# A change to a kernel

A Trainium2 kernel in raw Bass. Each change is traced through the code before it is run; then its result is given, and at the end why.

## The inputs

From the reference program:

~~~python
D_MODEL = 1024
BATCH = 1
SEQ = 2048
DEPTH = 2
GRID_W = 64
CTX_LEN = 256
N_EVEN = (DEPTH + 1) // 2
N_ODD = DEPTH // 2
MLA_HEADS = 8
MLA_Q_LORA = 256
MLA_KV_LORA = 128
MLA_NOPE = 64
MLA_ROPE = 32
MLA_V = 64
MLA_WIDTH = MLA_HEADS * MLA_V
ML_HEADS = 4
ML_WIDTH = D_MODEL // 2
ML_HEAD_DIM = ML_WIDTH // ML_HEADS
ML_CONV = 3
ML_CHUNK = 128
AB_IN = MLA_Q_LORA + MLA_KV_LORA + MLA_ROPE + MLA_WIDTH + 2 * ML_WIDTH
AB_MIX = MLA_WIDTH + ML_WIDTH
NA_HEADS = 8
NA_HEAD_DIM = 64
NA_WIDTH = NA_HEADS * NA_HEAD_DIM
WIN_R = 8
WIN_C = 16
GQA_HEADS = 8
GQA_KV_HEADS = 2
GQA_HEAD_DIM = 64
GQA_WIDTH = GQA_HEADS * GQA_HEAD_DIM
GQA_KV_WIDTH = GQA_KV_HEADS * GQA_HEAD_DIM
CD_IN = 4 * NA_WIDTH + GQA_WIDTH + 2 * GQA_KV_WIDTH + GQA_WIDTH
CD_MIX = NA_WIDTH + GQA_WIDTH
Q_BLOCK = 128
ROPE_BASE = 10000.0
EPS = 1e-6
kernel_name = 'hybrid_mla_mlstm_natten_gqa_dit'
~~~

The reference program's inputs, by name, type and shape:

~~~text
x: float32 [1, 2048, 1024]
c: float32 [1, 1024]
ctx: float32 [1, 256, 1024]
c_ctx: float32 [1024]
w_mod: float32 [2, 1024, 3072]
b_mod: float32 [2, 3072]
g_norm: float32 [2, 1024]
ab_w_in: float32 [1, 1024, 1952]
ab_w_out: float32 [1, 1024, 1024]
mla_g_q: float32 [1, 256]
mla_w_uq: float32 [1, 256, 768]
mla_g_kv: float32 [1, 128]
mla_w_ukv: float32 [1, 128, 1024]
ml_conv_w: float32 [1, 3, 512]
ml_conv_b: float32 [1, 512]
ml_w_q: float32 [1, 4, 128, 128]
ml_w_k: float32 [1, 4, 128, 128]
ml_w_v: float32 [1, 4, 128, 128]
ml_w_gate: float32 [1, 2, 1536, 8]
ml_b_gate: float32 [1, 2, 8]
ml_g_head: float32 [1, 512]
ml_skip: float32 [1, 512]
cd_w_in: float32 [1, 1024, 3328]
cd_w_out: float32 [1, 1024, 1024]
na_rpb: float32 [1, 8, 15, 31]
gqa_g_q: float32 [1, 64]
gqa_g_k: float32 [1, 64]
g_final: float32 [1024]
~~~

## The kernel

This version passes the check below. Parts that the changes do not touch are left out, as marked.

~~~python
from contextlib import ExitStack
import numpy as np
import concourse.bass as bass
from concourse import mybir
F32 = mybir.dt.float32
BF16 = mybir.dt.bfloat16
F32R = mybir.dt.float32r
ALU = mybir.AluOpType
ACT = mybir.ActivationFunctionType
AX = mybir.AxisListType
P = 128
D = 1024
KD = D // P
SEQ = 2048
CTX = 256
T = SEQ + CTX
CH = 256
NLAT = SEQ // CH
# ... lines 19 to 21 left out
TILES = T // P
HEADS = 8
MLA_Q, MLA_KV, NOPE, ROPE, VD = 256, 128, 64, 32, 64
MLA_D = NOPE + ROPE
ML_HEADS, ML_D, ML_W = 4, 128, 512
AB_IN = MLA_Q + MLA_KV + ROPE + HEADS * VD + 2 * ML_W
NA_W, GQA_W, KV_HEADS = 512, 512, 2
KV_W = KV_HEADS * 64
CD_IN = 4 * NA_W + 2 * GQA_W + 2 * KV_W
# ... lines 31 to 33 left out
class Scope:
    def __init__(self, nc, stack, stage):
        self.nc, self.stack, self.stage, self.sems = nc, stack, stage, []
        stack.callback(self.clear)
    def sb(self, name, shape, dt=F32):
        return self.stack.enter_context(self.nc.sbuf_tensor(f"{self.stage}_{name}", shape, dt))
    def ps(self, name, shape, dt=F32):
        return self.stack.enter_context(self.nc.psum_tensor(f"{self.stage}_{name}", shape, dt))
    def sem(self, name):
        self.sems.append(self.nc.alloc_semaphore(name=f"{self.stage}_{name}"))
        return self.sems[-1]
    def clear(self):
        if self.sems:
            self.nc.clear_and_free_semaphores(self.sems)
            self.nc.all_engine_barrier()
def loop_address(eng, value):
    held = eng.snap(value)
    eng.to_reg(held * 4)
    return held
# ... lines 53 to 57 left out
def reduced(x):
    return x.bitcast(F32R)
def modulation(nc, d):
    with ExitStack() as stack:
# ... lines 62 to 67 left out
        acc = s.ps("acc", [2, 6, 512])
        cond_in, silu_done, bias_in = s.sem("cond_in"), s.sem("silu_done"), s.sem("bias_in")
        w_in = [s.sem(f"w_in{k}") for k in range(4)]
# ... lines 71 to 73 left out
        def _(sp):
# ... lines 75 to 81 left out
            with sp.Fori(0, 2) as l:
                used = [sp.snap(l * KD + k - 3 if k >= 4 else l * (k + 5)) for k in range(KD)]
                for k in range(KD):
                    sp.wait_ge(w_used, used[k])
                    sp.dma_start(w[:, k % 4, :],
                                 d["w_mod"][bass.ds(l, 1), k * P:(k + 1) * P, :].rearrange("a p n -> p (a n)")
                                 ).then_inc(w_in[k % 4], 16)
# ... lines 89 to 93 left out
        def _(pe):
            pe.wait_ge(silu_done, 1)
            with pe.Fori(0, 2) as l:
                for k in range(KD):
                    pe.wait_ge(w_in[k % 4], l * 32 + 16 * (k // 4 + 1))
                    if k == 0:
                        pe.wait_ge(acc_free, l)
                    for n in range(6):
                        mm = nc.tensor.matmul(acc[:, n, :], act[:, k, :], w[:, k % 4, n * 512:(n + 1) * 512],
                                              start=k == 0, stop=k == KD - 1)
                    mm.then_inc(w_used, 1)
        @block.vector
        def _(v):
            v.wait_ge(bias_in, 64)
            for l in range(2):
                v.wait_ge(w_used, KD * (l + 1))
                nc.vector.tensor_tensor(out=out[:, l, :], in0=acc[:].rearrange("c a n -> c (a n)"), in1=bias[:, l, :],
                                        op=ALU.add).then_inc(acc_free, 1)
        @block.gpsimd
        def _(g):
            for l in range(2):
# ... lines 115 to 128 stand in the diff
        half = s.sb("half", [P, 2])
        stage = {"v": s.sb("stage_v", [P, 2, 1024]), "a": s.sb("stage_a", [P, 2, 1024])}
        vec = s.sb("vec", [P, 2, 2, KD])
        gn = s.sb("gn", [P, KD])
        gain = s.sb("gain", [P, NCH, KD])
# ... lines 134 to 140 stand in the diff
        trans_done, trans_free = s.sem("trans_done"), s.sem("trans_free")
        acc_done = {k: s.sem(f"acc_done_{k}") for k in "va"}
        acc_free = {k: s.sem(f"acc_free_{k}") for k in "va"}
        stored = {k: [s.sem(f"stored_{k}{j}") for j in range(2)] for k in "va"}
        groups_of = {False: lat_groups, True: ctx_groups}
        per = {k: sum(g[3] for g in lat_groups if g[0] == k) for k in "va"}
        sets = {k: sum(g[0] == k for g in lat_groups) for k in "va"}
        def numbered(n):
            count, group, found = {"v": 0, "a": 0}, {"v": 0, "a": 0}, []
            for g in groups_of[isinstance(n, int) and n == NLAT]:
                found.append((group[g[0]], count[g[0]], g))
                count[g[0]] += g[3]
                group[g[0]] += 1
            return found
        middle = len(lat_groups) // 2
# ... lines 156 to 162 stand in the diff
            for c in range(2):
                for what in range(2):
# ... lines 165 to 181 stand in the diff
                    sp.wait_ge(acc_free[lane], value)
                    st = stage[lane][:, q % 2, :]
                    if kind == "f":
                        sp.dma_start(dst[:, bass.ds(at, CH)].rearrange("(j p) t -> p j t", p=P),
                                     st[:, 0:count * CH].rearrange("p (j t) -> p j t", t=CH)
                                     ).then_inc(stored[lane][q % 2], 16)
                    else:
                        sp.dma_start(dst[bass.ds(at, CH), :].rearrange("(a p) n -> p a n", p=P),
                                     st[:, 0:2 * cols].rearrange("p (a n) -> p a n", a=2)
                                     ).then_inc(stored[lane][q % 2], 16)
            over_chunks(sp, chunk)
            for k in "va":
                for j in range(2):
                    sp.wait_ge(stored[k][j], 8 * (NLAT * sets[k] + sum(g[0] == k for g in ctx_groups)))
        @block.tensor
        def _(pe):
            pe.sem_inc(acc_free["v"], 2)
            pe.sem_inc(acc_free["a"], 2)
            pe.sem_inc(trans_free, 2)
            def transposes(n, u):
                pe.wait_ge(xn_done, n * 2 + 2)
                for q in range(4):
                    pe.wait_ge(trans_free, n * 4 + q + 1)
                    for kk in range(2):
# ... lines 206 to 212 stand in the diff
                    for i in range(count):
                        pe.wait_ge(acc_free[lane], n * per[lane] + first + i + 1)
# ... lines 215 to 230 stand in the diff
                else:
                    products(n, u, groups[:middle])
                    transposes(n + 1, 1 - u)
# ... lines 234 to 240 stand in the diff
                if of != lane:
                    continue
                eng.wait_ge(stored[lane][q % 2], n * (8 * sets[lane]) + 16 * (q // 2))
                wide = {"f": CH, "t": cols, "tt": 2 * cols}[kind]
                for i in range(count):
                    eng.wait_ge(acc_done[lane], n * per[lane] + first + i + 1)
                    move(stage[lane][:, q % 2, i * wide:(i + 1) * wide], acc[lane][:, (first + i) % 2, 0:wide]
                         ).then_inc(acc_free[lane], 1)
        @block.scalar
        def _(a):
# ... lines 251 to 261 stand in the diff
                groups = numbered(n)
                if isinstance(n, int):
                    leave(a, "a", n, groups, silu)
                else:
                    leave(a, "a", n, groups[:middle], silu)
                    modulate(n + 1, 1 - u)
                    leave(a, "a", n, groups[middle:], silu)
            a.wait_ge(gain_done, NCH)
            a.wait_ge(shift_done, NCH)
            modulate(0, 0)
            over_chunks(a, chunk)
        @block.vector
        def _(v):
# ... lines 275 to 287 stand in the diff
                if isinstance(n, int):
                    leave(v, "v", n, groups, nc.vector.tensor_copy)
# ... lines 290 to 296 stand in the diff
                nc.vector.tensor_scalar(vec[:, 1, c, :], vec[:, 1, c, :], 1.0, None, ALU.add).then_inc(gain_a, 1)
            v.wait_ge(gain_a, 2)
            for n in range(NCH):
                c = n // NLAT
                nc.vector.tensor_tensor(out=gain[:, n, :], in0=vec[:, 1, c, :], in1=gn[:], op=ALU.mult
# ... lines 302 to 327 stand in the diff
        wuq = s.sb("wuq", [P, 2, HEADS * MLA_D])
        wuk, wuv = s.sb("wuk", [P, HEADS * NOPE]), s.sb("wuv", [P, HEADS * VD])
        cos, sin = s.sb("cos", [MLA_D, T]), s.sb("sin", [MLA_D, T])
        cosk, sink = s.sb("cosk", [ROPE, T]), s.sb("sink", [ROPE, T])
# ... lines 332 to 347 left out
        acc = s.ps("acc", [P, 2, 512])
# ... lines 349 to 356 left out
        stored = [s.sem(f"stored{u}") for u in range(2)]
        STORES = 5
        block = stack.enter_context(nc.Block())
        @block.sync
        def _(sp):
            def load(n, u):
                at = n * CH
                if not isinstance(n, int):
                    at = sp.snap(at)
                sp.dma_start(c[:, u, :, :], d["p0"][0:384, bass.ds(at, CH)].rearrange("(j p) t -> p j t", p=P)
                             ).then_inc(c_in[u], 16)
                sp.dma_start(kr[:, u, :], d["p0"][384:384 + ROPE, bass.ds(at, CH)]).then_inc(c_in[u], 16)
            def chunk(n, u):
                free, at = n * STORES * 8 + u * STORES * 8, n * CH
                values = [n * 8 + 8, n + 1, n * 14 + 16]
                if not isinstance(n, int):
                    free, at, values = sp.snap(free), loop_address(sp, at), [sp.snap(x) for x in values]
                    sp.wait_ge(stored[1 - u], free)
# ... lines 375 to 401 left out
            for to, name in ((cos, "mla_cos"), (sin, "mla_sin"), (turn, "mla_turn")):
                sp.dma_start(to[:], d[name]).then_inc(const_in, 16)
# ... lines 404 to 410 left out
        def _(pe):
# ... lines 412 to 425 left out
            def chunk(n, u):
                pe.wait_ge(cn_done, n * 3 + 3)
                for h in range(HEADS):
                    pe.wait_ge(left, n * 14 + h + 1)
                    for k in range(2):
                        mm = nc.tensor.matmul(acc[0:MLA_D, h % 2, 0:CH], wuq[:, k, h * MLA_D:(h + 1) * MLA_D],
                                              cn[:, u, k, :], start=k == 0, stop=k == 1)
                    mm.then_inc(acc_done, 1)
# ... lines 434 to 475 left out
        def _(v):
# ... lines 477 to 480 left out
            def scale(n, u):
# ... lines 482 to 484 left out
                for j in range(3):
                    nc.vector.scalar_tensor_tensor(out=cn[:, u, j, :], in0=c[:, u, j, :], scalar=g[:, j:j + 1],
                                                   in1=inv[:, u, (j // 2) * CH:(j // 2) * CH + CH], op0=ALU.mult,
                                                   op1=ALU.mult).then_inc(cn_done, 1)
            def chunk(n, u):
                for h in range(HEADS):
                    v.wait_ge(rot_done, n * 8 + h + 1)
                    nc.vector.tensor_tensor(out=qr[:, u, h, :], in0=rot[0:MLA_D, h % 2, 0:CH],
                                            in1=sin[:, bass.ds(n * CH, CH)], op=ALU.mult).then_inc(turned, 1)
                    nc.vector.tensor_tensor(out=qc[:, u, h, :], in0=qs[:, u, h, :], in1=cos[:, bass.ds(n * CH, CH)],
                                            op=ALU.mult).then_inc(kept, 1)
# ... lines 496 to 501 left out
                nc.vector.tensor_tensor(out=krot[:, u, :], in0=rotk[0:ROPE, 0:CH], in1=sink[:, bass.ds(n * CH, CH)],
                                        op=ALU.mult).then_inc(turnedk, 1)
                nc.vector.tensor_tensor(out=kc[:, u, :], in0=kr[:, u, :], in1=cosk[:, bass.ds(n * CH, CH)],
                                        op=ALU.mult).then_inc(keptk, 1)
# ... lines 506 to 526 left out
def attention(nc, d, name, dim, q_src, k_src, v_src, gate_src, mix, with_ctx):
    with ExitStack() as stack:
        s = Scope(nc, stack, name)
# ... lines 530 to 533 left out
        steps = [(c, j) for c, (_, _, keys) in enumerate(q_chunks) for j in keys]
        pieces = [(t, j * 512, min(512, T - j * 512)) for t in range(SEQ // P) for j in range(5)]
        if with_ctx:
            pieces += [(t, SEQ, CTX) for t in range(SEQ // P, TILES)]
        NS, NP, NQ, QT = len(steps), len(pieces), len(q_chunks), heads_q // P
        scale = float(dim) ** -0.5
        NEGS = 2 if with_ctx else 1
# ... lines 541 to 547 stand in the diff
            carried.setdefault(carriers[i * len(carriers) // NP], []).append(i)
        stacked = 2 * dim <= P
        SPLITS = 6
        SKIP = -NS % (RS // 2)
# ... lines 552 to 557 left out
        k_raw, q_raw, v_raw = s.sb("k_raw", [dim, T]), s.sb("q_raw", [dim + 1, heads_q]), s.sb("v_raw", [P, TILES, VD])
# ... lines 559 to 561 left out
        ident = s.sb("ident", [P, P])
        prob = s.sb("prob", [P, RP, 512])
        prob_high, prob_low = s.sb("prob_high", [P, RS, 512]), s.sb("prob_low", [P, RS, 512])
        part = s.sb("part", [P, 2, NP])
        neg = s.sb("neg", [P, 2, QT])
        row = s.sb("row", [QT, 2, P])
        gate = s.sb("gate", [VD, 2, 512])
        inv, share, out = s.sb("inv", [VD, 512]), s.sb("share", [VD, 512]), s.sb("out", [VD, 2, 512])
        first = s.ps("first", [P, 2, 512])
        score = s.ps("score", [P, 2, 512])
        acc = s.ps("acc", [P, 2, 512])
        turned = s.ps("turned", [QT, 512])
        made, ident_in = s.sem("made"), s.sem("ident_in")
        qkv_in = [s.sem(f"qkv_in{u}") for u in range(2)]
        gate_in = [s.sem(f"gate_in{u}") for u in range(2)]
        stored = [s.sem(f"stored{u}") for u in range(2)]
# ... lines 578 to 585 left out
        def over_heads(eng, body):
            body(0, 0, True, True)
            with eng.Fori(0, HEADS // 2 - 1) as i:
                body(i * 2 + 1, 1, False, True)
                body(i * 2 + 2, 0, False, True)
            body(HEADS - 1, 1, False, False)
# ... lines 592 to 598 stand in the diff
                    sp.wait_ge(kb_done, wait[1])
                sp.dma_start(k_raw[:], k_src[bass.ds(h, 1), :, :].rearrange("a r t -> (a r) t")
# ... lines 601 to 640 stand in the diff
            for b in range(2):
                sp.wait_ge(stored[b], 16 * HEADS * NQ // 2)
        @block.tensor
        def _(pe):
# ... lines 645 to 647 left out
            def find(h, u, i):
                t, col, wide = pieces[i]
                pe.wait_ge(first_free, h * NP + i + 1)
                nc.tensor.matmul(first[:, i % 2, 0:wide], qb[:, t * P:(t + 1) * P], kb[:, col:col + wide],
                                 start=True, stop=True).then_inc(first_done, 1)
            def turn(h, u):
                pe.wait_ge(neg_done, h * NEGS + NEGS)
                pe.wait_ge(row_done, h)
                nc.tensor.transpose(turned[:, 0:P], neg[:, u, :], ident[:]).then_inc(turn_done, 1)
            def scores(h, u, g):
                c, j = steps[g]
                col, wide, _ = q_chunks[c]
# ... lines 660 to 663 left out
                for i, (ks, qs, rows) in enumerate(products):
                    mm = nc.tensor.matmul(score[:, n % 2, 0:wide], reduced(ks[0:rows, u, j * P:(j + 1) * P]),
                                          reduced(qs[0:rows, u, col:col + wide]), start=i == 0, stop=i == len(products) - 1)
                mm.then_inc(score_done, 1)
            def values(h, u, g):
                c, j = steps[g]
                col, wide, keys = q_chunks[c]
# ... lines 671 to 674 left out
                to = acc[:, (u * NQ + c) % 2, 0:wide]
                nc.tensor.matmul(to, reduced(v_high[:, u, j, :]), reduced(prob_high[:, n, 0:wide]),
                                 start=j == keys[0], stop=False)
                nc.tensor.matmul(to, reduced(v_rest[:, u, j, :]), reduced(prob_high[:, n, 0:wide]), start=False, stop=False)
                nc.tensor.matmul(to, reduced(v_high[:, u, j, :]), reduced(prob_low[:, n, 0:wide]),
# ... lines 680 to 701 left out
            pe.wait_ge(ident_in, 16)
# ... lines 703 to 709 left out
        def _(a):
# ... lines 711 to 714 left out
            def again(h, u):
                a.wait_ge(split_done, h * SPLITS + 1)
                nc.scalar.copy(reduced(k_high[dim:2 * dim, u, :]), k_high[0:dim, u, :]).then_inc(again_done, 1)
                a.wait_ge(split_done, h * SPLITS + 4)
                nc.scalar.copy(reduced(q_rest[0:dim, u, :]), q_high[0:dim, u, :]).then_inc(again_done, 1)
            def part_high(h, u, g, is_first):
                wide = q_chunks[steps[g][0]][1]
# ... lines 722 to 725 left out
                nc.scalar.copy(reduced(prob_high[:, slot(u, g), 0:wide]), prob[:, n % RP, 0:wide]).then_inc(high_done, 1)
            def head(h, u, is_first, more):
                a.wait_ge(row_in[u], h * 8 - u * 8 + 16)
                nc.scalar.copy(reduced(q_max[dim:dim + 1, u, :]), q_raw[dim:dim + 1, :]).then_inc(row_set, 1)
                for g in range(NS):
                    wide = q_chunks[steps[g][0]][1]
# ... lines 732 to 750 left out
        def _(g_):
            def head(h, u, is_first, more):
                for g in range(NS):
                    wide = q_chunks[steps[g][0]][1]
                    n = u * NS + g
                    g_.wait_ge(high_done, h * NS + g + 1)
                    nc.gpsimd.tensor_tensor(out=reduced(prob_low[:, slot(u, g), 0:wide]), in0=prob[:, n % RP, 0:wide],
                                            in1=prob_high[:, slot(u, g), 0:wide], op=ALU.subtract).then_inc(low_done, 1)
            over_heads(g_, head)
        @block.vector
        def _(v):
            def round_to(to, source):
                return nc.vector.tensor_copy(reduced(to), source)
            def split(h, u, i):
# ... lines 765 to 780 left out
                ins.then_inc(split_done, 1)
            def reduce(h, u, i):
                wide = pieces[i][2]
                v.wait_ge(first_done, h * NP + i + 1)
                nc.vector.tensor_reduce(part[:, u, i:i + 1], first[:, i % 2, 0:wide], AX.X, ALU.max).then_inc(first_free, 1)
# ... lines 786 to 853 left out
        gate = s.sb("gate", [P, 2, D])
        gf = s.sb("gf", [P, D])
        ssq, ms, rstd, half = (s.sb(n, [P, 2, 2]) for n in ("ssq", "ms", "rstd", "half"))
        acc = s.ps("acc", [P, 2, D])
        w_in, gate_in, half_done = s.sem("w_in"), s.sem("gate_in"), s.sem("half_done")
        m_in = [s.sem(f"m_in{u}") for u in range(2)]
        stored = [s.sem(f"stored{u}") for u in range(2)]
# ... lines 861 to 875 left out
            def load(at, u):
                sp.dma_start(m[:, u, :, :], mix[:, bass.ds(at, CH)].rearrange("(k p) t -> p k t", p=P)).then_inc(m_in[u], 16)
                sp.dma_start(x[:, u, :, :], x_src[bass.ds(at, CH), :].rearrange("(a p) n -> p a n", p=P)).then_inc(m_in[u], 16)
# ... lines 879 to 945 left out
def gqa_qkv(nc, d):
    with ExitStack() as stack:
        s = Scope(nc, stack, "gqa")
        NT = 5
# ... lines 950 to 960 left out
        stored = [s.sem(f"stored{u}") for u in range(2)]
# ... lines 962 to 964 left out
        STORES = 7
        LOADS = 3
# ... lines 967 to 969 left out
            def load(at, u):
                q_at = SEQ - CH if isinstance(at, int) and at == SEQ else at
                sp.dma_start(c[:, u, 0:4, :], d["gq"][:, bass.ds(q_at, CH)].rearrange("(j p) t -> p j t", p=P)
                             ).then_inc(c_in[u], 16)
                sp.dma_start(c[:, u, 4, :], d["gk"][:, bass.ds(at, CH)]).then_inc(c_in[u], 16)
                sp.dma_start(vt[:, u, :, :], d["gv"][bass.ds(at, CH), :].rearrange("(a p) n -> p a n", p=P)
                             ).then_inc(c_in[u], 16)
# ... lines 977 to 1067 left out
NA_TILES = WIN_R * GRID_W // P + 1
# ... lines 1069 to 1071 left out
BIAS_W = 128
MASKED = -1e30
def na_window(t):
    last = SEQ // P - NA_TILES
# ... lines 1076 to 1079 left out
def neighbourhood(nc, d):
    with ExitStack() as stack:
        s = Scope(nc, stack, "na")
        NU = SEQ // P
        q, k = s.sb("q", [64, 2, SEQ]), s.sb("k", [64, 2, T])
        v_ = s.sb("v", [P, 2, TILES, P])
        gate, out = s.sb("gate", [64, 2, SEQ]), s.sb("out", [64, 2, SEQ])
        ident, zeros = s.sb("ident", [P, P]), s.sb("zeros", [P, HEADS * 19 * BIAS_W // P])
# ... lines 1088 to 1096 left out
        trans = s.ps("trans", [P, 2, 512])
        acc = s.ps("acc", [P, 2, 512])
        made, zeros_out, table_out, const_in = s.sem("made"), s.sem("zeros_out"), s.sem("table_out"), s.sem("const_in")
        head_in = [s.sem(f"head_in{u}") for u in range(2)]
        stored = [s.sem(f"stored{u}") for u in range(2)]
# ... lines 1102 to 1106 left out
        LOADS = 6
# ... lines 1108 to 1120 left out
            def load(h, u):
                sp.dma_start(k[:, u, :], d["nak"][bass.ds(h * 64, 64), :]).then_inc(head_in[u], 16)
                sp.dma_start(q[:, u, :], d["naq"][bass.ds(h * 64, 64), 0:SEQ]).then_inc(head_in[u], 16)
                sp.dma_start(v_[:, u, :, 0:64], d["nav"][:, bass.ds(h * 64, 64)].rearrange("(j p) n -> p j n", p=P)
                             ).then_inc(head_in[u], 16)
                sp.dma_start(gate[:, u, :], d["gate_na"][bass.ds(h * 64, 64), 0:SEQ]).then_inc(head_in[u], 16)
                table = d["na_table"]
                for b in range(2):
                    source = bass.AP(tensor=table.tensor, offset=table.offset + h * (19 * BIAS_W) + (1 - b) * BIAS_W,
                                     ap=[[1, GRID_W], [BIAS_W, NA_DIFFS], [1, GRID_W]])
                    sp.dma_start(raw[b * GRID_W:(b + 1) * GRID_W, u, :, :], source).then_inc(head_in[u], 16)
# ... lines 1132 to 1286 left out
def mlstm_chunks(nc, d, s, gi, gf):
    H = ML_HEADS
    R = GATE_ROWS
# ... lines 1290 to 1299 left out
    acc = s.ps("acc", [P, 2, 512])
# ... lines 1301 to 1306 left out
    stored = [s.sem(f"stored{u}") for u in range(2)]
# ... lines 1308 to 1441 left out
def mlstm_scans(nc, d, s, gi, gf):
    R = GATE_ROWS
# ... lines 1444 to 1447 left out
    ident = s.sb("ident", [P, P])
    cols = s.sb("cols", [P, 2, TILES, R])
# ... lines 1450 to 1554 left out
def mlstm_recurrence(nc, d):
    with ExitStack() as stack:
        s = Scope(nc, stack, "mlr")
        H, R = ML_HEADS, GATE_ROWS
# ... lines 1559 to 1565 left out
        cols = s.sb("cols", [P, 2 * TILES * R])
# ... lines 1567 to 1572 left out
        stored = [[s.sem(f"stored{dr}{u}") for u in range(2)] for dr in range(2)]
# ... lines 1574 to 1606 left out
            def load(dr, u, tile, start):
                into = loaded[dr][u]
                sp.dma_start(rows[:, dr, u, :], d["ml_rows"][dr, bass.ds(tile, 1), :].rearrange("o n -> (o n)")
                             .partition_broadcast(P)).then_inc(into, 16)
                sp.dma_start(kt[:, dr, u, :], d["lk"][bass.ds(tile, 1)].rearrange("o p n -> (o p) n")).then_inc(into, 16)
                sp.dma_start(qt[:, dr, u, :], d["lq"][bass.ds(tile, 1)].rearrange("o p n -> (o p) n")).then_inc(into, 16)
                sp.dma_start(ktok[:, dr, u, :], d["ltok"][0, bass.ds(start, P), :]).then_inc(into, 16)
                sp.dma_start(vt[:, dr, u, :, 0:P], by_head(d["ltok"][1, bass.ds(start, P), :])).then_inc(into, 16)
            def store(at, done, u):
                for dr in range(2):
                    sp.wait_ge(h_made[dr], done)
                    sp.dma_start(d["hd"][dr, bass.ds(at, 1)].rearrange("o p n -> (o p) n"), hd[:, dr, u, :]
                                 ).then_inc(stored[dr][u], 16)
# ... lines 1620 to 1737 left out
def mlstm_output(nc, d):
    with ExitStack() as stack:
# ... lines 1740 to 1742 left out
        h, centred, square, root, rstd, normed, skipped = (s.sb(n, [P, 2, ML_W]) for n in (
            "h", "centred", "square", "root", "rstd", "normed", "skipped"))
# ... lines 1745 to 1750 left out
        stored = [s.sem(f"stored{u}") for u in range(2)]
# ... lines 1752 to 1755 left out
        def _(sp):
# ... lines 1757 to 1772 left out
            def store(n, u):
                at, done = n * CH, n + 3
                if not isinstance(n, int):
                    at, done = loop_address(sp, at), sp.snap(done)
                sp.wait_ge(out_made, done)
                for a in range(2):
                    sp.dma_start(d["mix0"][512:, bass.ds(at, CH)][:, a * P:(a + 1) * P].rearrange("(h p) l -> p h l", p=P),
                                 out[:, u, a, :].rearrange("p (h l) -> p h l", h=H)).then_inc(stored[u], 16)
# ... lines 1781 to 1798 left out
        def _(v):
            def chunk(n, u):
# ... lines 1801 to 1806 left out
                nc.vector.tensor_tensor(out=centred[:], in0=h[:], in1=mu[:], op=ALU.subtract).then_inc(centred_made, 1)
                v.wait_ge(root_made, n + 1)
                nc.vector.reciprocal(rstd[:], root[:]).then_inc(rstd_made, 1)
                v.wait_ge(rstd_made, n + 1)
                v.wait_ge(added, n * H)
                nc.vector.tensor_tensor(out=normed[:], in0=centred[:], in1=rstd[:], op=ALU.mult).then_inc(normed_made, 1)
# ... lines 1813 to 1815 left out
                for k in range(H):
                    head = slice(k * P, (k + 1) * P)
                    nc.vector.scalar_tensor_tensor(out=out[:, u, :, head], in0=normed[:, :, head], scalar=gain[:, k:k + 1],
                                                   in1=skipped[:, :, head], op0=ALU.mult, op1=ALU.add).then_inc(added, 1)
# ... lines 1820 to 1827 left out
        def _(a):
            def chunk(n, u):
                a.wait_ge(loaded[u], n * 48 - u * 48 + 96)
                a.wait_ge(added, n * H)
                for k in range(H):
                    head = slice(k * P, (k + 1) * P)
                    ins = nc.scalar.activation(skipped[:, :, head], xc[:, u, :, head], ACT.Copy, scale=skip[:, k:k + 1])
                ins.then_inc(skip_made, 1)
# ... lines 1836 to 1845 left out
        def _(pe):
            def chunk(n, u):
                for x, total, ready, free, done in ((h, mu, h_made, centred_made, mu_done),
                                                    (square, var, square_made, root_made, var_done)):
                    pe.wait_ge(ready, n + 1)
                    pe.wait_ge(free, n)
                    for a in range(2):
                        mm = nc.tensor.matmul(total[:, a, :], mean[:], x[:, a, :], start=True, stop=True)
                    mm.then_inc(done, 1)
# ... lines 1855 to 1864 left out
def shape_constants():
    def rotary(rows, first, dim):
# ... lines 1867 to 1872 left out
        for base in range(first, rows, dim):
# ... lines 1874 to 1882 left out
    c = {"ident": np.eye(P, dtype=np.float32)}
# ... lines 1884 to 1887 left out
    for t in (0, 1, 2, SEQ // P - 2, SEQ // P - 1):
        first, var = na_window(t)
        assert first - t == NA_OFFSETS[var]
        for b in range(2):
            row = 2 * t + b
            top = min(max(row - WIN_R // 2, 0), ROWS - WIN_R)
            for j in range(NA_TILES):
                for a in range(2):
                    if top <= 2 * (first + j) + a < top + WIN_R:
                        for col in range(GRID_W):
                            left = min(max(col - WIN_C // 2, 0), GRID_W - WIN_C)
                            mask[var, b, col, j, a, left:left + WIN_C] = 0.0
# ... lines 1900 to 1904 left out
def build(nc, ins, out, scratch_kind="Internal", stages=(0, 99)):
    d = dict(ins)
    for name, shape in SCRATCH.items():
        if name not in d:
# ... lines 1909 to 1922 stand in the diff
        lambda: output(nc, d, 1, d["mix1"], d["cd_w_out"][0], d["x1"], out[0], False, True),
    ]
    for step in steps[stages[0]:stages[1]]:
        step()
def kernel(**inputs):
# ... lines 1928 to 1931 left out
    laid["x_all"] = np.concatenate([laid["x"][0], laid["ctx"][0]], axis=0)
# ... lines 1933 to 1935 left out
    arrays, ins = {}, {}
    for name, a in laid.items():
        arrays[f"in_{name}_dram"] = a = np.ascontiguousarray(a)
        ins[name] = nc.dram_tensor(f"in_{name}_dram", a.shape, mybir.dt.from_np(a.dtype), kind="ExternalInput").ap()
    out = nc.dram_tensor("out_0_dram", (1, SEQ, D), F32, kind="ExternalOutput").ap()
    build(nc, ins, out)
    r = run(nc, [arrays], core_ids=[0])
    return r.results[0]["out_0_dram"]
~~~

## The check

Each version is built for the chip and then run in the instruction-level simulator with its race detector on. The run must end, and the outputs must be finite and agree with the reference within bounds. A version can fail by a data race, a semaphore race, a deadlock, NaN or inf, wrong values, a read of memory that it has not written, or a refusal by the build. The simulator fills memory that was never written with NaN and refuses most reads of bytes that still belong to an earlier tile. The race detector takes semaphore waits and drains, with what follows from them, as order. Queue order serves between TensorE's matmuls and transposes, except in the row-tile case below; on another engine it does not order a compute instruction's write after an earlier compute instruction's read, whatever the distance. It also counts as data races, when nothing orders them, two engines on one PSUM bank and 32-partition quadrant, reads included; two matmuls from different row tiles of one tiling mode into one bank and quadrant; and two Pool instructions in which different Q7 cores both read or both write the same 16 partitions, the cores being counted from each operand's start partition. A wait on an engine's compute instruction covers its earlier compute instructions. Most reads of SBUF or PSUM bytes last written under another tensor's name are refused, padding included.

## Change 1, to the kernel above

~~~diff
--- before.py
+++ after.py
@@ -115,14 +115,15 @@
                 g.wait_ge(acc_free, l + 1)
                 g.dma_start(d["mod"][l], out[:, l, :]).then_inc(out_done, 16)
             g.wait_ge(out_done, 32)
-def projection(nc, d, layer, x_src, w_src, width, lat_groups, ctx_groups):
+def projection(nc, d, layer, name, x_src, w_src, w_col, width, lat_groups, ctx_groups):
     with ExitStack() as stack:
-        s = Scope(nc, stack, f"proj{layer}")
-        w = s.sb("w", [P, KD, width])
+        s = Scope(nc, stack, name)
+        w_high, w_low = s.sb("w_high", [P, KD, width]), s.sb("w_low", [P, KD, width])
+        w_raw = s.sb("w_raw", [P, 2, width // 2])
         ident = s.sb("ident", [P, P])
-        x = s.sb("x", [P, 2, 2, D])
-        ht = s.sb("ht", [P, 2, KD, CH])
-        junk = s.sb("junk", [P, 2, D])
+        x = s.sb("x", [P, 2, D])
+        h_high, h_low, h_raw = s.sb("h_high", [P, 2, KD, CH]), s.sb("h_low", [P, 2, KD, CH]), s.sb("h_raw", [P, KD, CH])
+        junk = s.sb("junk", [P, 2, D], BF16)
         ssq = s.sb("ssq", [P, 2, 2])
         ms = s.sb("ms", [P, 2, 2])
         rstd = s.sb("rstd", [P, 2, 2])
@@ -134,7 +135,10 @@
         shift = s.sb("shift", [P, NCH, KD])
         trans = s.ps("trans", [P, 2, 512])
         acc = {"v": s.ps("acc_v", [P, 2, 512]), "a": s.ps("acc_a", [P, 2, 512])}
-        w_in, ident_in, vec_in = s.sem("w_in"), s.sem("ident_in"), s.sem("vec_in")
+        w_high_made, w_split, h_high_made, h_split = (s.sem(n) for n in (
+            "w_high_made", "w_split", "h_high_made", "h_split"))
+        w_in = [s.sem(f"w_in{u}") for u in range(2)]
+        ident_in, vec_in = s.sem("ident_in"), s.sem("vec_in")
         x_in = [s.sem(f"x_in{u}") for u in range(2)]
         gain_a, gain_done, shift_done, half_done = s.sem("gain_a"), s.sem("gain_done"), s.sem("shift_done"), s.sem("half_done")
         ssq_done, ms_done, rstd_done, xn_done = s.sem("ssq_done"), s.sem("ms_done"), s.sem("rstd_done"), s.sem("xn_done")
@@ -156,7 +160,7 @@
         block = stack.enter_context(nc.Block())
         @block.sync
         def _(sp):
-            sp.dma_start(x[:, 0, :, :], x_src[0:CH, :].rearrange("(a p) n -> p a n", p=P)).then_inc(x_in[0], 16)
+            sp.dma_start(x[:], x_src[0:CH, :].rearrange("(a p) n -> p a n", p=P)).then_inc(x_in[0], 16)
             sp.dma_start(ident[:], d["ident"]).then_inc(ident_in, 16)
             sp.dma_start(gn[:], d["g_norm"][layer].rearrange("(k p) -> p k", p=P),
                          allow_slow_non_contiguous=True).then_inc(vec_in, 16)
@@ -165,17 +169,21 @@
                     sp.dma_start(vec[:, what, c, :],
                                  d["mod"][layer, c, what * D:(what + 1) * D].rearrange("(k p) -> p k", p=P),
                                  allow_slow_non_contiguous=True).then_inc(vec_in, 16)
-            for k in range(KD):
-                sp.dma_start(w[:, k, :], w_src[k * P:(k + 1) * P, :]).then_inc(w_in, 16)
+            for i in range(2 * KD):
+                if i > 1:
+                    sp.wait_ge(w_split, i - 1)
+                at = w_col + (i % 2) * (width // 2)
+                sp.dma_start(w_raw[:, i % 2, :], w_src[i // 2 * P:(i // 2 + 1) * P, at:at + width // 2]
+                             ).then_inc(w_in[i % 2], 16)
             def chunk(n, u):
                 last = isinstance(n, int)
                 groups = numbered(n)
                 freed = [n * per[g[0]] + first + g[3] + 2 for _, first, g in groups]
-                used, at = n * 4, n * CH
+                used, at = n * 4 + 4, n * CH
                 if not last:
                     freed, used, at = [sp.snap(f) for f in freed], sp.snap(used), loop_address(sp, at)
                     sp.wait_ge(trans_done, used)
-                    sp.dma_start(x[:, 1 - u, :, :],
+                    sp.dma_start(x[:],
                                  x_src[bass.ds(at + CH, CH), :].rearrange("(a p) n -> p a n", p=P)
                                  ).then_inc(x_in[1 - u], 16)
                 for (q, first, (lane, kind, col, count, cols, dst)), value in zip(groups, freed):
@@ -206,7 +214,7 @@
                         for a in range(2):
                             k = 2 * q + kk
                             mm = nc.tensor.transpose(trans[:, q % 2, kk * CH + a * P:kk * CH + (a + 1) * P],
-                                                     x[:, u, a, k * P:(k + 1) * P], ident[:])
+                                                     x[:, a, k * P:(k + 1) * P], ident[:])
                     mm.then_inc(trans_done, 1)
             def products(n, u, groups):
                 for q, first, (lane, kind, col, count, cols, dst) in groups:
@@ -215,16 +223,20 @@
                         bank = acc[lane][:, (first + i) % 2, :]
                         for a in ([0, 1] if kind == "tt" else [i]):
                             for k in range(KD):
-                                if kind == "f":
-                                    mm = nc.tensor.matmul(bank[:, 0:CH], w[:, k, col + i * P:col + (i + 1) * P],
-                                                          ht[:, u, k, :], start=k == 0, stop=k == KD - 1)
-                                else:
-                                    to = a * cols if kind == "tt" else 0
-                                    mm = nc.tensor.matmul(bank[:, to:to + cols], ht[:, u, k, a * P:(a + 1) * P],
-                                                          w[:, k, col:col + cols], start=k == 0, stop=k == KD - 1)
+                                for j, (w, h) in enumerate(((w_high, h_high), (w_high, h_low), (w_low, h_high))):
+                                    first_of, last_of = k == 0 and j == 0, k == KD - 1 and j == 2
+                                    if kind == "f":
+                                        mm = nc.tensor.matmul(
+                                            bank[:, 0:CH], w[:, k, col + i * P:col + (i + 1) * P].bitcast(F32R),
+                                            h[:, u, k, :].bitcast(F32R), start=first_of, stop=last_of)
+                                    else:
+                                        to = a * cols if kind == "tt" else 0
+                                        mm = nc.tensor.matmul(
+                                            bank[:, to:to + cols], h[:, u, k, a * P:(a + 1) * P].bitcast(F32R),
+                                            w[:, k, col:col + cols].bitcast(F32R), start=first_of, stop=last_of)
                         mm.then_inc(acc_done[lane], 1)
             def chunk(n, u):
-                pe.wait_ge(trans_free, n * 4 + 6)
+                pe.wait_ge(h_split, n + 1)
                 groups = numbered(n)
                 if isinstance(n, int):
                     products(n, u, groups)
@@ -234,7 +246,7 @@
                     products(n, u, groups[middle:])
             pe.wait_ge(ident_in, 16)
             transposes(0, 0)
-            pe.wait_ge(w_in, 16 * KD)
+            pe.wait_ge(w_split, 2 * KD)
             over_chunks(pe, chunk)
         def leave(eng, lane, n, groups, move):
             for q, first, (of, kind, col, count, cols, dst) in groups:
@@ -251,11 +263,12 @@
             def silu(out, in_):
                 return nc.scalar.activation(out, in_, ACT.Silu)
             def modulate(n, u):
+                a.wait_ge(h_split, n)
                 for q in range(4):
                     a.wait_ge(trans_done, n * 4 + q + 1)
                     for kk in range(2):
                         k = 2 * q + kk
-                        ins = nc.scalar.activation(ht[:, u, k, :], trans[:, q % 2, kk * CH:(kk + 1) * CH], ACT.Identity,
+                        ins = nc.scalar.activation(h_raw[:, k, :], trans[:, q % 2, kk * CH:(kk + 1) * CH], ACT.Identity,
                                                    scale=gain[:, bass.ds(n, 1), k], bias=shift[:, bass.ds(n, 1), k])
                     ins.then_inc(trans_free, 1)
             def chunk(n, u):
@@ -275,13 +288,13 @@
             def normalise(n, u):
                 v.wait_ge(x_in[u], (n - u) * 8 + 16)
                 for a in range(2):
-                    nc.vector.tensor_tensor_reduce(junk[:, a, :], x[:, u, a, :], x[:, u, a, :], 1.0, 0.0, ALU.mult,
+                    nc.vector.tensor_tensor_reduce(junk[:, a, :], x[:, a, :], x[:, a, :], 1.0, 0.0, ALU.mult,
                                                    ALU.add, ssq[:, u, a:a + 1]).then_inc(ssq_done, 1)
                 v.wait_ge(ssq_done, n * 2 + 2)
                 nc.vector.tensor_scalar(ms[:, u, :], ssq[:, u, :], 1.0 / D, EPS, ALU.mult, ALU.add).then_inc(ms_done, 1)
                 v.wait_ge(rstd_done, n + 1)
                 for a in range(2):
-                    nc.vector.tensor_scalar(x[:, u, a, :], x[:, u, a, :], rstd[:, u, a:a + 1], None, ALU.mult
+                    nc.vector.tensor_scalar(x[:, a, :], x[:, a, :], rstd[:, u, a:a + 1], None, ALU.mult
                                             ).then_inc(xn_done, 1)
             def chunk(n, u):
                 groups = numbered(n)
@@ -290,7 +303,12 @@
                 else:
                     leave(v, "v", n, groups[:1], nc.vector.tensor_copy)
                     normalise(n + 1, 1 - u)
-                    leave(v, "v", n, groups[1:], nc.vector.tensor_copy)
+                    leave(v, "v", n, groups[1:-1], nc.vector.tensor_copy)
+                    high(n + 1, 1 - u)
+                    leave(v, "v", n, groups[-1:], nc.vector.tensor_copy)
+            def high(n, u):
+                v.wait_ge(trans_free, n * 4 + 6)
+                nc.vector.tensor_copy(reduced(h_high[:, u, :, :]), h_raw[:]).then_inc(h_high_made, 1)
             nc.vector.memset(half[:], -0.5).then_inc(half_done, 1)
             v.wait_ge(vec_in, 80)
             for c in range(2):
@@ -302,26 +320,38 @@
                                         ).then_inc(gain_done, 1)
                 nc.vector.tensor_copy(shift[:, n, :], vec[:, 0, c, :]).then_inc(shift_done, 1)
             normalise(0, 0)
+            high(0, 0)
+            for i in range(2 * KD):
+                half_no = slice(i % 2 * (width // 2), (i % 2 + 1) * (width // 2))
+                v.wait_ge(w_in[i % 2], 16 * (i // 2) + 16)
+                nc.vector.tensor_copy(reduced(w_high[:, i // 2, half_no]), w_raw[:, i % 2, :]).then_inc(w_high_made, 1)
+                v.wait_ge(w_high_made, i + 1)
+                nc.vector.tensor_tensor(out=reduced(w_low[:, i // 2, half_no]), in0=w_raw[:, i % 2, :],
+                                        in1=w_high[:, i // 2, half_no], op=ALU.subtract).then_inc(w_split, 1)
             over_chunks(v, chunk)
         @block.gpsimd
         def _(g):
             def root(n, u):
                 g.wait_ge(ms_done, n + 1)
                 nc.gpsimd.tensor_tensor(out=rstd[:, u, :], in0=ms[:, u, :], in1=half[:], op=ALU.pow).then_inc(rstd_done, 1)
+                g.wait_ge(h_high_made, n + 1)
+                nc.gpsimd.tensor_tensor(out=reduced(h_low[:, u, :, :]), in0=h_raw[:], in1=h_high[:, u, :, :],
+                                        op=ALU.subtract).then_inc(h_split, 1)
             g.wait_ge(half_done, 1)
             over_chunks(g, root)
 def proj0_groups(d):
     o = MLA_Q + MLA_KV + ROPE
     return [("v", "f", 0, 4, P, d["p0"]), ("a", "f", o, 4, P, d["gate0"]),
             ("v", "f", o + 512, 4, P, d["u"]), ("a", "f", o + 1024, 4, P, d["z"])]
-def proj1_groups(d):
+def na_groups(d):
     n = NA_W
-    g0, gk = 4 * n, 4 * n + GQA_W
     nk, nv = ("v", "f", n, 4, P, d["nak"]), ("v", "t", 2 * n, 2, n, d["nav"])
-    gkk, gv = ("v", "f", gk, 1, P, d["gk"]), ("v", "tt", gk + KV_W, 1, KV_W, d["gv"])
-    lat = [("v", "f", 0, 4, P, d["naq"]), nk, ("a", "f", 3 * n, 4, P, d["gate_na"]), ("v", "f", g0, 4, P, d["gq"]),
-           ("a", "f", gk + 2 * KV_W, 4, P, d["gate_gqa"]), nv, gkk, gv]
-    return lat, [nk, nv, gkk, gv]
+    return [("v", "f", 0, 4, P, d["naq"]), nk, nv], [nk, nv]
+def rest_groups(d):
+    g = NA_W
+    gkk, gv = ("v", "f", g + GQA_W, 1, P, d["gk"]), ("v", "tt", g + GQA_W + KV_W, 1, KV_W, d["gv"])
+    return [("a", "f", 0, 4, P, d["gate_na"]), ("v", "f", g, 4, P, d["gq"]),
+            ("a", "f", g + GQA_W + 2 * KV_W, 4, P, d["gate_gqa"]), gkk, gv], [gkk, gv]
 def mla_qkv(nc, d):
     with ExitStack() as stack:
         s = Scope(nc, stack, "mla")
@@ -541,7 +571,7 @@
         LAG, RP, RS = 6, 4, 8
         ends = {sum(len(x[2]) for x in q_chunks[:c + 1]) - 1 + LAG: c for c in range(NQ)}
         TURN = 68
-        PREPARE = 15
+        PREPARE = 13
         carriers = [g for g in range(PREPARE + 1, TURN - 1) if not any(e <= g < e + 3 for e in ends)]
         carried = {}
         for i in range(NP):
@@ -592,7 +622,7 @@
         block = stack.enter_context(nc.Block())
         @block.sync
         def _(sp):
-            def load(h, u, wait):
+            def load(h, feature, u, wait):
                 if wait is not None:
                     sp.wait_ge(split_done, wait[0])
                     sp.wait_ge(qb_done, wait[1])
@@ -601,40 +631,40 @@
                              ).then_inc(qkv_in[u], 16)
                 sp.dma_start(q_raw[0:dim, :], q_src[bass.ds(h, 1), :, 0:heads_q].rearrange("a r t -> (a r) t")
                              ).then_inc(qkv_in[u], 16)
-                sp.dma_start(v_raw[:], v_src[:, bass.ds(h * VD, VD)].rearrange("(j p) n -> p j n", p=P)
+                sp.dma_start(v_raw[:], v_src[:, bass.ds(feature, VD)].rearrange("(j p) n -> p j n", p=P)
                              ).then_inc(qkv_in[u], 16)
-            def store(at, u, c, done):
+            def store(feature, u, c, done):
                 col, wide, _ = q_chunks[c]
                 b = (u * NQ + c) % 2
                 sp.wait_ge(out_done, done)
-                sp.dma_start(mix[bass.ds(at * VD, VD), col:col + wide], out[:, b, 0:wide]).then_inc(stored[b], 16)
+                sp.dma_start(mix[bass.ds(feature, VD), col:col + wide], out[:, b, 0:wide]).then_inc(stored[b], 16)
             def head(h, u, is_first, more):
-                at = h if isinstance(h, int) else sp.snap(h)
                 free = [h * SPLITS + SPLITS, h + 1]
                 gated = [h * NQ + c for c in range(NQ)]
                 done = [h * NQ + c + 3 for c in range(NQ)]
                 turned_at, last = h + 2, h * NQ + 2
-                before = h - 1
+                feature, before, after, after_feature = h * VD, (h - 1) * VD, h + 1, (h + 1) * VD
                 if not isinstance(h, int):
                     free = [sp.snap(x) for x in free]
-                    turned_at, last, before = sp.snap(turned_at), sp.snap(last), sp.snap(before)
+                    turned_at, last, after = sp.snap(turned_at), sp.snap(last), sp.snap(after)
+                    feature, before, after_feature = (loop_address(sp, x) for x in (feature, before, after_feature))
                     gated, done = [sp.snap(x) for x in gated], [sp.snap(x) for x in done]
                 if more:
-                    load(at + 1, 1 - u, free)
+                    load(after, after_feature, 1 - u, free)
                 if not is_first:
                     store(before, 1 - u, NQ - 1, last)
                 for c, (col, wide, _) in enumerate(q_chunks):
                     b = (u * NQ + c) % 2
                     sp.wait_ge(out_done, gated[c] + 1)
-                    sp.dma_start(gate[:, b, 0:wide], gate_src[bass.ds(at * VD, VD), col:col + wide]).then_inc(gate_in[b], 16)
+                    sp.dma_start(gate[:, b, 0:wide], gate_src[bass.ds(feature, VD), col:col + wide]).then_inc(gate_in[b], 16)
                     if c == 3 and more:
                         sp.wait_ge(row_done, turned_at)
                         sp.dma_start(q_raw[dim:dim + 1, :].rearrange("a (t n) -> a t n", n=P), row[:, 1 - u, :]
                                      ).then_inc(row_in[1 - u], 16)
                     if c < NQ - 1 or not more:
-                        store(at, u, c, done[c])
+                        store(feature, u, c, done[c])
             sp.dma_start(ident[:], d["ident"]).then_inc(ident_in, 16)
-            load(0, 0, None)
+            load(0, 0, 0, None)
             sp.wait_ge(row_done, 1)
             sp.dma_start(q_raw[dim:dim + 1, :].rearrange("a (t n) -> a t n", n=P), row[:, 0, :]).then_inc(row_in[0], 16)
             over_heads(sp, head)
@@ -1909,14 +1939,15 @@
             d[name] = nc.dram_tensor("scr_" + name, shape, F32, kind=scratch_kind).ap()
     steps = [
         lambda: modulation(nc, d),
-        lambda: projection(nc, d, 0, d["x_all"], d["ab_w_in"][0], AB_IN, proj0_groups(d), proj0_groups(d)),
+        lambda: projection(nc, d, 0, "proj0", d["x_all"], d["ab_w_in"][0], 0, AB_IN, proj0_groups(d), proj0_groups(d)),
         lambda: mla_qkv(nc, d),
         lambda: attention(nc, d, "mla_att", MLA_D, d["mq"], d["mk"], d["mv"], d["gate0"], d["mix0"], True),
         lambda: mlstm_inputs(nc, d),
         lambda: mlstm_recurrence(nc, d),
         lambda: mlstm_output(nc, d),
         lambda: output(nc, d, 0, d["mix0"], d["ab_w_out"][0], d["x_all"], d["x1"], True, False),
-        lambda: projection(nc, d, 1, d["x1"], d["cd_w_in"][0], CD_IN, *proj1_groups(d)),
+        lambda: projection(nc, d, 1, "proj1", d["x1"], d["cd_w_in"][0], 0, 3 * NA_W, *na_groups(d)),
+        lambda: projection(nc, d, 1, "proj2", d["x1"], d["cd_w_in"][0], 3 * NA_W, CD_IN - 3 * NA_W, *rest_groups(d)),
         lambda: gqa_qkv(nc, d),
         lambda: attention(nc, d, "gqa_att", 64, d["dq"], d["dk"], d["dv"], d["gate_gqa"], d["mix1"][512:], False),
         lambda: neighbourhood(nc, d),
~~~

### Trace

1. The hunks in order.
 - Signature: `projection` gains `name` and `w_col`. Buffers become `w_high`, `w_low`, `w_raw` (two halves), one `x`, `h_high`/`h_low` (two slots), one `h_raw`, and a bf16 `junk`.
 - Semaphores: `w_high_made`, `w_split`, `h_high_made`, `h_split` and a two-way `w_in`.
 - SP: the first `x` load changes, weights are streamed in 16 halves, and the next `x` load waits for `trans_done` at `n * 4 + 4`.
 - PE: transposes read the single `x`; each product is three F32R matmuls; waits move to `h_split` and `w_split`.
 - ACT: `modulate` writes `h_raw` after `h_split`. DVE: `high` and the weight split are added, and `leave` is cut at `[1:-1]` and `[-1:]`. Pool: `h_low` is added.
 - Groups: `proj1_groups` is split into `na_groups` and `rest_groups`.
 - Attention: `PREPARE` 15 to 13, and feature addresses are held by `loop_address`.
 - `build`: projection now runs three times.

2. Space at the widest call, width 1952. `w_high` and `w_low` take 2·8·1952·4 = 124928 B; `w_raw` 7808; `ident` 512; `x` 8192; `h_high` plus `h_low` 32768; `h_raw` 8192; `junk` 4096; the two stages 16384. That is 202880 B, and the small tensors add under 1 KiB. The Trainium skill, on SBUF, puts the usable size at about 208 KiB (212992 B) per partition. About 9 KB remain.

3. Weight stream. Can a load overwrite a half still being read? Trip i=2 waits `w_split` ≥ 1, which follows the subtract of half 0, and that follows its copy through `w_high_made`. Trip 15 waits for 14, and half 13 used the same slot. `w_in[i % 2]` is waited at 16, 16, 32, 32 up to 128, with at most one load in flight per semaphore. PE waits `w_split` ≥ 16 before any product. Closed by `sp.wait_ge(w_split, i - 1)`.

4. Single `x`. The load for n+1 follows `trans_done` ≥ 4n+4, which counts all four groups of transposes of chunk n. Those follow `xn_done`, hence the in-place scaling and the earlier reads. For n=0 the value is 4, for n=7 it is 32. No overlap.

5. `h_raw`, `h_high`, `h_low`. `modulate(n)` waits `h_split` ≥ n, so Pool has read chunk n-1's `h_raw`, and DVE before it through `h_high_made`. `high(n)` waits `trans_free` ≥ 4n+6: two initial increments plus 4(n+1). Is slot 1-u still being read by PE when `high(n+1, 1-u)` writes it? DVE has by then passed an `acc_done` of chunk n: group 0 in proj0 and proj1, and `gq` within `groups[1:-1]` in proj2. The wait covers PE's earlier chunk n-1 products. Ordered, and Pool's `h_low` follows by `h_high_made`.

6. Start-up cycle? `high(0, 0)` needs ACT's `modulate(0, 0)`, which needs transposes, `x` and the `vec` loads; SP issues those before its first `w_split` wait. Pool's `root(0)` gives `rstd`, then `h_low`. No cycle there. In steady state PE's `transposes(n+1)` needs `normalise(n+1)`, which DVE does after `groups[:1]`, and PE has already produced that group. proj0 proceeds.

7. Operands. `w_high`, `w_low`, `h_high` and `h_low` are written through `reduced`, and all matmul operands are those tensors. The Pool subtract uses SBUF only. `junk` in bf16 is the elementwise output while the sum goes to F32 `ssq`; the Trainium skill does not say how a builder check treats this, so a small doubt stays.

8. The group split against the stage bookkeeping. `numbered` restarts `group` at 0 on every call. proj0 has two "v" and two "a" groups per latent chunk, and the former proj1 had six and two: all even. `na_groups` has three "v" groups (naq, nk, nv). `rest_groups` also has three "v" (gq, gkk, gv) and two "a". So `sets["v"]` is 3 in both new calls. Does the arithmetic still hold for an odd count?

9. The lines are `eng.wait_ge(stored[lane][q % 2], n * (8 * sets[lane]) + 16 * (q // 2))` and, after each store, `.then_inc(stored[lane][q % 2], 16)`. In proj1, chunk 0: q=0 waits 0 on slot 0, q=1 waits 0 on slot 1, q=2 waits 16 on slot 0. After chunk 0, `stored_v0` = 32 and `stored_v1` = 16.

10. Chunk 1, q=0: it waits for `stored_v0` ≥ 24. The full requirement is 32, so the bound is short. q=2's store is in flight from 16 to 32; the Trainium skill, on DMA semaphores, warns that an intermediate value does not tell which bytes have been read or landed. A stage overwrite is possible here.

11. Chunk 1, q=1: DVE waits for `stored_v1` ≥ 24. Only one store per chunk posts to slot 1, so it stands at 16. The next increment is chunk 1's q=1 store, which SP issues only after `acc_free["v"]` reaches `n * per + first + count + 2` = 10+4+4+2 = 20. DVE must itself make those moves, after this same wait. DVE waits on SP's store, and SP waits on DVE. Is the count raised elsewhere? The only printed increments of `stored` are the two branches of the store. The cycle stands on every schedule.

12. Could the end save it? The final wait is 8·(8·3+2) = 208 on both slots, while slot 1 can reach at most 9·16 = 144. That wait cannot be met either. The context chunk does not repair it.

13. Remaining places. rest_groups' columns start at 3·512, and `w_col` adds that to the loads; 1536 + 1792 = 3328 = CD_IN. In attention, `before` = (h-1)·64 and `after_feature` = (h+1)·64 match the slices at `bass.ds(feature, VD)`. For `PREPARE` = 13 the deciding lines are left out, so it carries no weight.

14. Ranking. proj0 runs through. The bound in step 10 is a possible race in proj1, dependent on a partly complete DMA. The starved `stored_v1` wait of step 11 is certain, in chunk 1 of proj1. The forecast is a hang of DVE against SP.

Verdict before the run: it deadlocks (chance of passing: 4 in 100).

### Result

The version failed with a semaphore race.

~~~text
SemaphoreRace: DVE (I-30468) waits for semaphore $124 proj1_stored_v0 >= 24, which can be met part-way through SP (I-14622) (incremented it to 32): on hardware the wait may pass before all of it has landed.
~~~

## Trying a fix

Step 10 found it: `proj1_stored_v0` ≥ 24 is chunk 1's bound, and 32 is reached by chunk 0's q=2 store. Steps 11 and 12 show the same slip at slot 1 and the final wait. Counting stores per slot cures all three and leaves the group split intact.

~~~diff
--- before.py
+++ after.py
@@ -201,5 +201,6 @@
             for k in "va":
                 for j in range(2):
-                    sp.wait_ge(stored[k][j], 8 * (NLAT * sets[k] + sum(g[0] == k for g in ctx_groups)))
+                    sp.wait_ge(stored[k][j], 16 * (NLAT * ((sets[k] + 1 - j) // 2)
+                                                   + (sum(g[0] == k for g in ctx_groups) + 1 - j) // 2))
         @block.tensor
         def _(pe):
@@ -253,5 +254,5 @@
                 if of != lane:
                     continue
-                eng.wait_ge(stored[lane][q % 2], n * (8 * sets[lane]) + 16 * (q // 2))
+                eng.wait_ge(stored[lane][q % 2], n * (16 * ((sets[lane] + 1 - q % 2) // 2)) + 16 * (q // 2))
                 wide = {"f": CH, "t": cols, "tt": 2 * cols}[kind]
                 for i in range(count):
~~~

With three sets, slot 0 advances 32 per chunk and slot 1 advances 16, so every wait equals all earlier stores of its slot. The final waits become 272 and 144, both reachable; even counts keep their old values. No space or semaphore is added. proj2 gets the same cure. The remaining risk is a fault hidden behind proj1: the order inside proj2, the addresses in attention, or `PREPARE` = 13, whose deciding lines are left out. Chance of passing: 83 in 100.

The patched version passed the check.

The run confirms both waits in all three projections; the patched version was not run on a chip. The patch cures the fault and keeps the group split. At the chunk boundary, q=2 of one chunk and q=0 of the next share slot 0, so DVE must see the former's store landed before it refills that slot. The loop wait and the final wait were not tested apart.

## Why change 1 failed

The wait gives each slot half of `sets[lane]` stores per chunk, which holds only when that count is even. The deciding rule is the Trainium skill's on DMA semaphores: only the full 16 of a store means that it has landed. In the passing kernel, two and six "v" groups and two "a" groups made every wait a multiple of 16.

A chip would be harmed: half-way through a store, engines may still be reading the stage that DVE overwrites, and the starved slot-1 wait behind it could not be met (not run).

The trace in hindsight. Step 10 had the reported fault, down to the number. Step 14 then went wrong by calling it "a possible race", "dependent on a partly complete DMA", and ranking the hang above it. The wait lies half-way through one store whatever the schedule, so the checker can object as soon as DVE meets it.

Program order also settles the ranking: `leave(v, "v", n, groups[:1], nc.vector.tensor_copy)` puts the q=0 wait ahead of the q=1 wait of step 11.

Steps 11 and 12 recount correctly, but their hang lies behind the race, and no run shows it. The patched version has neither: in chunk 1 its q=1 wait is 16 on slot 1, which chunk 0 supplies, and its final waits are 272 and 144, what seventeen and nine stores give.

To carry over. When the number of stores per loop trip that share two alternating slots becomes odd, recompute each slot's wait per trip. Where a semaphore gets only the 16 of each store, a wait for a value that is not a multiple of 16, and is above what the engine already knows to have landed, either can be met part-way through a store or is short of the next one. A multiple of 16 can be wrong as well: the old formula gives 48 for q=0 of chunk 2, where the four earlier stores of slot 0 make 64. When a trace finds both a race and a hang, ask which wait comes first in program order.
